# Last expert's w2 load, output buffering and the tail of SP-queue DMAs in a fused mixture-of-experts MLP

A Trainium2 kernel in Tile, reviewed for correctness before it was run.

## The reference

~~~python
import numpy as np
def setup_inputs():
    n_experts, capacity, hidden, expert_hidden = 8, 256, 512, 2048
    return {
        "x": np.random.randn(n_experts, capacity, hidden).astype(np.float32),
        "w1": np.random.randn(n_experts, hidden, expert_hidden).astype(np.float32),
        "w2": np.random.randn(n_experts, expert_hidden, hidden).astype(np.float32),
        "b1": np.random.randn(n_experts, expert_hidden).astype(np.float32),
        "b2": np.random.randn(n_experts, hidden).astype(np.float32),
    }
def reference(x: np.ndarray, w1: np.ndarray, w2: np.ndarray,
              b1: np.ndarray, b2: np.ndarray) -> np.ndarray:
    h = np.matmul(x, w1) + b1[:, np.newaxis, :]
    h = np.maximum(h, 0)
    return (np.matmul(h, w2) + b2[:, np.newaxis, :]).astype(np.float32)
import numpy as _np_drawn
_drawn = setup_inputs
def setup_inputs():
    _np_drawn.random.seed(5911908)
    return _drawn()
~~~

## The kernel before

This version passed the check below.

~~~python
from contextlib import ExitStack
import concourse.bass as bass
import concourse.tile as tile
from concourse import bass_utils, mybir
from concourse._compat import with_exitstack
@with_exitstack
def kernel_body(
    ctx: ExitStack,
    tc: tile.TileContext,
    x: bass.AP,
    w1: bass.AP,
    w2: bass.AP,
    b1: bass.AP,
    b2: bass.AP,
    out: bass.AP,
):
    nc = tc.nc
    fp32 = mybir.dt.float32
    fp16 = mybir.dt.float16
    E, T, H = x.shape
    M = w1.shape[2]
    P = 128
    nTB = T // P
    nKC = H // P
    nJ = M // P
    B = 32
    nB = P // B
    LAG = 3
    REUSED = {E - 2: 2, E - 1: 3}
    LATE = range(E - 2)
    PARTS = {E - 2: ((0, 25, False), (25, 121, True), (121, 128, False))}
    nXF32 = 2
    X_LOADS = {2: 2, 4: 4}
    def ordered(ins):
        return tc.keep_in_program_order(ins)
    singles = ctx.enter_context(tc.tile_pool(name="singles", bufs=1))
    w1_pool = ctx.enter_context(tc.tile_pool(name="w1", bufs=3))
    w2_pool = ctx.enter_context(tc.tile_pool(name="w2", bufs=3))
    w2t_pool = ctx.enter_context(tc.tile_pool(name="w2t", bufs=1))
    x_pool = ctx.enter_context(tc.tile_pool(name="xp", bufs=1))
    xT_pool = ctx.enter_context(tc.tile_pool(name="xTp", bufs=2))
    hT_pool = ctx.enter_context(tc.tile_pool(name="hT", bufs=LAG + 1))
    out_pool = ctx.enter_context(tc.tile_pool(name="outp", bufs=E - 2))
    psum_h = ctx.enter_context(tc.tile_pool(name="psum_h", bufs=3, space=bass.MemoryType.PSUM))
    psum_o = ctx.enter_context(tc.tile_pool(name="psum_o", bufs=2, space=bass.MemoryType.PSUM))
    ones1 = singles.tile([1, P], fp16)
    b2_sb = singles.tile([1, E * H], fp16)
    b1_rows = singles.tile([E * nB, M // nB], fp32)
    b1T = singles.tile([P, nJ * B + nB - 1], fp32)
    x16 = [None] * E
    xT = [None] * E
    w1_sb = [None] * E
    w2_sb = [None] * E
    hT = [None] * E
    results = []
    pending = {}
    def load_x(first, n):
        R = n * T // P
        t = x_pool.tile([P, R, H], fp16, tag=f"x{first}", name=f"x{first}")
        ordered(nc.gpsimd.dma_start(
            out=t, in_=x[first : first + n].rearrange("e (p r) h -> (e p) r h", r=R)
        ))
        for i in range(n):
            x16[first + i] = (t, i * (P // n), R)
    def load_w1(e):
        w1_sb[e] = w1_pool.tile([P, nKC, M], fp16, tag="w1", name="w1sb")
        ordered(nc.gpsimd.dma_start(
            out=w1_sb[e], in_=w1[e].rearrange("(p kc) m -> p kc m", kc=nKC)
        ))
    def load_w2(e):
        src = w2[e].rearrange("(p j) h -> p j h", j=nJ)
        w2_sb[e] = []
        t = w2_pool.tile([P, nJ, H], fp16, tag="w2", name="w2sb")
        ordered(nc.gpsimd.dma_start(out=t, in_=src))
        w2_sb[e].append((0, nJ, t))
    def load_w2_piece(e, lo, hi):
        t = w2t_pool.tile([P, hi - lo, H], fp16, tag=f"w2_{lo}", name=f"w2_{lo}")
        src = w2[e].rearrange("(p j) h -> p j h", j=nJ)
        ordered(nc.gpsimd.dma_start(out=t, in_=src[:, lo:hi, :]))
        if w2_sb[e] is None:
            w2_sb[e] = []
        w2_sb[e].append((lo, hi, t))
    def transposes(e):
        t, p0, R = x16[e]
        n = R // nTB
        xT[e] = xT_pool.tile([P, nKC, T], fp16, tag="xT", name="xT")
        for g in range(T // R // B):
            src = t[p0 + B * g : p0 + B * (g + 1)]
            for b in range(nB):
                block = src[:, :, b * (H // nB) : (b + 1) * (H // nB)].rearrange(
                    "p (n tb) (i kc) -> p tb kc n i", tb=nTB, kc=nKC)
                out = xT[e][b * B : (b + 1) * B].rearrange(
                    "p kc (tb g i n) -> p tb g kc n i", tb=nTB, i=B, n=n)
                if n == 1:
                    nc.vector.transpose(out=out[:, :, g, :, 0, :], in_=block[:, :, :, 0, :])
                    continue
                for tb in range(nTB):
                    nc.vector.transpose(out=out[:, tb, g], in_=block[:, tb])
    def first_product(e):
        hT[e] = hT_pool.tile([P, nJ, T], fp16, tag="hT", name="hT")
        for j in range(nJ):
            bias_at = j * B + e * nB + nB - 1
            ph = psum_h.tile([P, T], fp32, tag="ph", name="ph")
            for kc in range(nKC):
                ordered(nc.tensor.matmul(
                    out=ph,
                    lhsT=w1_sb[e][:, kc, :].rearrange("p (q j) -> p q j", j=nJ)[:, :, j],
                    rhs=xT[e][:, kc, :],
                    start=(kc == 0),
                    stop=(kc == nKC - 1),
                ))
            nc.scalar.activation(
                out=hT[e][:, j, :],
                in_=ph,
                func=mybir.ActivationFunctionType.Relu,
                bias=b1T[:, bias_at : bias_at + 1],
                scale=1.0,
            )
            if j == nJ // 2 and e + 1 < E:
                transposes(e + 1)
    def flush(e):
        dst, src = pending.pop(e)
        ordered(nc.gpsimd.dma_start(out=dst, in_=src))
    def store(e, po):
        if e in REUSED:
            out_sb = results[REUSED[e]]
        else:
            results.append(out_pool.tile([P, nTB, H], fp32, tag="out", name="out"))
            out_sb = results[e]
        nc.vector.tensor_copy(out=out_sb[:, 0, :], in_=po[0])
        nc.scalar.copy(out=out_sb[:, 1, :], in_=po[1])
        dst = out[e].rearrange("(p tb) h -> p tb h", tb=nTB)
        if e in LATE:
            pending[e] = (dst, out_sb)
            return
        for p0, p1, scalar in PARTS.get(e, ((0, P, False),)):
            (nc.scalar if scalar else nc.sync).dma_start(out=dst[p0:p1], in_=out_sb[p0:p1])
    def second_product(e):
        po = []
        for tb in range(nTB):
            t = psum_o.tile([P, H], fp32, tag=f"po{tb}", name=f"po{tb}")
            po.append(t)
            ordered(nc.tensor.matmul(
                out=t, lhsT=ones1, rhs=b2_sb[0:1, e * H : (e + 1) * H], start=True, stop=False,
            ))
        for lo, hi, t in w2_sb[e]:
            for tb in range(nTB):
                for j in range(lo, hi):
                    ordered(nc.tensor.matmul(
                        out=po[tb],
                        lhsT=hT[e][:, j, tb * P : (tb + 1) * P],
                        rhs=t[:, j - lo, :],
                        start=False,
                        stop=(j == nJ - 1),
                    ))
        store(e, po)
    x32 = []
    for e in range(nXF32):
        x32.append(out_pool.tile([P, nTB, H], fp32, tag="out", name="x32"))
        nc.sync.dma_start(out=x32[e], in_=x[e].rearrange("(p tb) h -> p tb h", tb=nTB))
    load_w1(0)
    ordered(nc.gpsimd.dma_start(
        out=b2_sb,
        in_=b2.rearrange("e h -> (e h)").rearrange("(o f) -> o f", o=1),
    ))
    ordered(nc.gpsimd.dma_start(out=b1_rows, in_=b1.rearrange("e (b i) -> (e b) i", b=nB)))
    nc.vector.memset(ones1, 1.0)
    for e in range(nXF32):
        t = x_pool.tile([P, nTB, H], fp16, tag=f"x{e}", name=f"x{e}")
        nc.vector.tensor_copy(out=t, in_=x32[e])
        x16[e] = (t, 0, nTB)
        if e == 0:
            transposes(e)
    for b in range(nB):
        nc.vector.transpose(
            out=b1T[b * B : (b + 1) * B, nB - 1 - b : nB - 1 - b + nJ * B],
            in_=b1_rows.rearrange("r (i j) -> r j i", j=nJ),
        )
    ring = []
    for s in range(1, E + LAG - 1):
        if s < E:
            if s in X_LOADS:
                ring.append((s - 2, load_x, (s, X_LOADS[s])))
            ring.append((s - 2, load_w1, (s,)))
        if s >= LAG:
            ring.append((s - 2, load_w2, (s - LAG,)))
    for lo, hi in ((0, 8), (8, 12), (12, 16)):
        ring.append((0, load_w2_piece, (E - 1, lo, hi)))
    for e in LATE:
        ring.append((e + LAG + 1, flush, (e,)))
    for s in range(E + LAG):
        while ring and ring[0][0] <= s:
            _, put, args = ring.pop(0)
            put(*args)
        if s < E:
            first_product(s)
        if s >= LAG:
            second_product(s - LAG)
    assert not ring and not pending
_INS = ['x', 'w1', 'w2', 'b1', 'b2']
_OUTS = [((8, 256, 512), 'float32')]
def kernel(**inputs):
    import numpy as _np
    import concourse.bacc as _bacc
    import concourse.tile as _tile
    from concourse import mybir as _mybir
    from concourse.bass_utils import run_bass_kernel_spmd as _run
    nc = _bacc.Bacc("TRN2", target_bir_lowering=False, num_devices=1)
    arrays, args = {}, []
    for name in _INS:
        a = _np.ascontiguousarray(inputs[name])
        if a.dtype.kind in "iu":
            a = a.astype(_np.int64)
        arrays[f"in_{name}_dram"] = a
        args.append(nc.dram_tensor(f"in_{name}_dram", a.shape, _mybir.dt.from_np(a.dtype), kind="ExternalInput").ap())
    for i, (shape, dtype) in enumerate(_OUTS):
        dt = _mybir.dt.from_np(_np.dtype(dtype))
        args.append(nc.dram_tensor(f"out_{i}_dram", shape, dt, kind="ExternalOutput").ap())
    with _tile.TileContext(nc) as tc:
        kernel_body(tc, *args)
    r = _run(nc, [arrays], core_ids=[0])
    got = tuple(r.results[0][f"out_{i}_dram"] for i in range(len(_OUTS)))
    return got[0]
~~~

## The change

The kernel runs eight experts' two-layer MLP, with the second product three steps behind the first and all weight loads on the GpSimd queue in a fixed order. This version puts the last expert's w2 into the common three-slot w2 pool, loaded in two halves so that its second product can start on the first half. The output pool grows to eight slots, so no result tile is reused by hand, and the last two experts store whole tiles from SP. After the last store, SP issues sixteen small DMAs of distinct sizes from x into a scratch tile.

~~~diff
--- before.py
+++ after.py
@@ -25,23 +25,21 @@
     nJ = M // P
     B = 32
     nB = P // B
     LAG = 3
-    REUSED = {E - 2: 2, E - 1: 3}
     LATE = range(E - 2)
-    PARTS = {E - 2: ((0, 25, False), (25, 121, True), (121, 128, False))}
+    PARTS = {}
     nXF32 = 2
     X_LOADS = {2: 2, 4: 4}
     def ordered(ins):
         return tc.keep_in_program_order(ins)
     singles = ctx.enter_context(tc.tile_pool(name="singles", bufs=1))
     w1_pool = ctx.enter_context(tc.tile_pool(name="w1", bufs=3))
     w2_pool = ctx.enter_context(tc.tile_pool(name="w2", bufs=3))
-    w2t_pool = ctx.enter_context(tc.tile_pool(name="w2t", bufs=1))
     x_pool = ctx.enter_context(tc.tile_pool(name="xp", bufs=1))
     xT_pool = ctx.enter_context(tc.tile_pool(name="xTp", bufs=2))
     hT_pool = ctx.enter_context(tc.tile_pool(name="hT", bufs=LAG + 1))
-    out_pool = ctx.enter_context(tc.tile_pool(name="outp", bufs=E - 2))
+    out_pool = ctx.enter_context(tc.tile_pool(name="outp", bufs=E))
     psum_h = ctx.enter_context(tc.tile_pool(name="psum_h", bufs=3, space=bass.MemoryType.PSUM))
     psum_o = ctx.enter_context(tc.tile_pool(name="psum_o", bufs=2, space=bass.MemoryType.PSUM))
     ones1 = singles.tile([1, P], fp16)
     b2_sb = singles.tile([1, E * H], fp16)
@@ -51,9 +49,8 @@
     xT = [None] * E
     w1_sb = [None] * E
     w2_sb = [None] * E
     hT = [None] * E
-    results = []
     pending = {}
     def load_x(first, n):
         R = n * T // P
         t = x_pool.tile([P, R, H], fp16, tag=f"x{first}", name=f"x{first}")
@@ -66,21 +63,13 @@
         w1_sb[e] = w1_pool.tile([P, nKC, M], fp16, tag="w1", name="w1sb")
         ordered(nc.gpsimd.dma_start(
             out=w1_sb[e], in_=w1[e].rearrange("(p kc) m -> p kc m", kc=nKC)
         ))
-    def load_w2(e):
+    def load_w2(e, pieces=((0, nJ),)):
         src = w2[e].rearrange("(p j) h -> p j h", j=nJ)
-        w2_sb[e] = []
-        t = w2_pool.tile([P, nJ, H], fp16, tag="w2", name="w2sb")
-        ordered(nc.gpsimd.dma_start(out=t, in_=src))
-        w2_sb[e].append((0, nJ, t))
-    def load_w2_piece(e, lo, hi):
-        t = w2t_pool.tile([P, hi - lo, H], fp16, tag=f"w2_{lo}", name=f"w2_{lo}")
-        src = w2[e].rearrange("(p j) h -> p j h", j=nJ)
-        ordered(nc.gpsimd.dma_start(out=t, in_=src[:, lo:hi, :]))
-        if w2_sb[e] is None:
-            w2_sb[e] = []
-        w2_sb[e].append((lo, hi, t))
+        w2_sb[e] = w2_pool.tile([P, nJ, H], fp16, tag="w2", name="w2sb")
+        for lo, hi in pieces:
+            ordered(nc.gpsimd.dma_start(out=w2_sb[e][:, lo:hi], in_=src[:, lo:hi]))
     def transposes(e):
         t, p0, R = x16[e]
         n = R // nTB
         xT[e] = xT_pool.tile([P, nKC, T], fp16, tag="xT", name="xT")
@@ -121,36 +110,37 @@
     def flush(e):
         dst, src = pending.pop(e)
         ordered(nc.gpsimd.dma_start(out=dst, in_=src))
     def store(e, po):
-        if e in REUSED:
-            out_sb = results[REUSED[e]]
-        else:
-            results.append(out_pool.tile([P, nTB, H], fp32, tag="out", name="out"))
-            out_sb = results[e]
+        out_sb = out_pool.tile([P, nTB, H], fp32, tag="out", name="out")
         nc.vector.tensor_copy(out=out_sb[:, 0, :], in_=po[0])
         nc.scalar.copy(out=out_sb[:, 1, :], in_=po[1])
         dst = out[e].rearrange("(p tb) h -> p tb h", tb=nTB)
         if e in LATE:
             pending[e] = (dst, out_sb)
             return
         for p0, p1, scalar in PARTS.get(e, ((0, P, False),)):
-            (nc.scalar if scalar else nc.sync).dma_start(out=dst[p0:p1], in_=out_sb[p0:p1])
+            ordered((nc.scalar if scalar else nc.sync).dma_start(out=dst[p0:p1], in_=out_sb[p0:p1]))
+        if e == E - 1:
+            marks = singles.tile([16, 16, P], fp32)
+            for m in range(1, 17):
+                ordered(nc.sync.dma_start(out=marks[:m, m - 1, : 8 * m], in_=x[0, :m, : 8 * m]))
     def second_product(e):
         po = []
         for tb in range(nTB):
             t = psum_o.tile([P, H], fp32, tag=f"po{tb}", name=f"po{tb}")
             po.append(t)
             ordered(nc.tensor.matmul(
                 out=t, lhsT=ones1, rhs=b2_sb[0:1, e * H : (e + 1) * H], start=True, stop=False,
             ))
-        for lo, hi, t in w2_sb[e]:
+        half = nJ // 2 if e == E - 1 else nJ
+        for lo in range(0, nJ, half):
             for tb in range(nTB):
-                for j in range(lo, hi):
+                for j in range(lo, lo + half):
                     ordered(nc.tensor.matmul(
                         out=po[tb],
                         lhsT=hT[e][:, j, tb * P : (tb + 1) * P],
-                        rhs=t[:, j - lo, :],
+                        rhs=w2_sb[e][:, j, :],
                         start=False,
                         stop=(j == nJ - 1),
                     ))
         store(e, po)
@@ -183,10 +173,9 @@
                 ring.append((s - 2, load_x, (s, X_LOADS[s])))
             ring.append((s - 2, load_w1, (s,)))
         if s >= LAG:
             ring.append((s - 2, load_w2, (s - LAG,)))
-    for lo, hi in ((0, 8), (8, 12), (12, 16)):
-        ring.append((0, load_w2_piece, (E - 1, lo, hi)))
+    ring.append((E + LAG - 3, load_w2, (E - 1, ((0, nJ // 2), (nJ // 2, nJ)))))
     for e in LATE:
         ring.append((e + LAG + 1, flush, (e,)))
     for s in range(E + LAG):
         while ring and ring[0][0] <= s:
~~~

## The check

The check is the build for the chip, then a run in the instruction-level simulator with its race detector on. The run must end, and the outputs must be finite and agree with the reference within bounds. The ways it can end:

A. it passes
B. a data race: two accesses to the same memory (SBUF, PSUM or DRAM) that nothing orders, a PSUM bank conflict among them
C. a semaphore race: a wait that different increments can meet, or an increment or clear that is not ordered with a wait and can change what the wait sees
D. deadlock or hang: instructions wait on each other for ever, whether the build finds the cycle, the simulator stops, or the run times out
E. NaN or inf turns up in an output or on the way
F. wrong values: finite, but they differ from the reference by more than the check allows
G. a read of memory that was never written or still holds another tile's data, or an access out of bounds
H. the build refuses the kernel: no space, an operand or instruction that the hardware rules do not allow, or a check of the builder such as low-precision accumulation
I. the chip stops the program with an error

## The review, before the run

**SBUF space.** This is the first risk, because `bufs=E` and `marks` add memory.
- Per partition, before: singles about 12.3 KiB, w1 48, w2 48, w2t 16, x 16, xT 4, hT 32, out 6×4 = 24, about 200 KiB in all.
- After: w2t loses 16 KiB, out gains 8, and `marks` at 16×128×4 B adds 8. The total is unchanged, so what fitted before still fits.
- PSUM is unchanged at 3 + 2×2 = 7 banks.

**Ring order and w2 slots.** `ring.append((E + LAG - 3, load_w2, ...))` has time 8 and stands ahead of the flushes.
- Step 7 therefore pops w2(6) and stops. Step 8 pops w2(7) and flushes 0 to 4, and step 9 pops flush 5.
- `pending[4]` is set in step 7 and `pending[5]` in step 8, so each `pop` finds its key. The closing assert holds.
- With three slots, w2(7) takes the slot of w2(4), whose last reader is second_product(4) in step 7.
- The GpSimd queue reads w2(4) [after sp1], w2(5) [sp2], w2(6) [sp3], w2(7) [sp4], flushes.
- The PE order is fp7, sp4, sp5, sp6, sp7. Each load waits only for a product three earlier, and sp4 needs only w2(4). There is no cycle.
- `w2_sb[7]` is assigned in step 8 and read in step 10.

**Two writers of one w2 tile.** Both halves are issued from GpSimd through `ordered`, so both come after the slot wait. They write disjoint `[:, lo:hi]` ranges, and Tile tracks each matmul's read against them. All 16 j rows are written before use.

**Second product.** For e = 7, `half` is 8, so the order is tb0 j0–7, tb1 j0–7, tb0 j8–15, tb1 j8–15.
- `po[0]` and `po[1]` are 2 KiB each and sit in different banks, so the two open accumulation groups do not clear each other's bits. The Trainium skill's PSUM page confines the clearing to one bank.
- The only `start=True` is the bias matmul, and `stop` falls on j = 15. Other experts use `half = 16` and run one pass.

**Output tiles.** Two x32 tiles and eight results share eight slots.
- The x32 tiles are released after `tensor_copy(out=t, in_=x32[e])`. No result therefore has to wait for a flush, even though flush 0 now comes as late as step 8.
- Each result tile is written whole by DVE (row 0) and ACT (row 1) before its DMA reads it.
- With `PARTS = {}`, experts 6 and 7 store partitions 0 to 128, so the whole output is covered.

**Marks.** `marks[:m, m - 1, : 8 * m]` uses at most 16 partitions, row 15 and 128 columns, which is in bounds.
- Each m has its own row, so the writes are disjoint. Source and destination are both `[m, 8m]` fp32, so no cast is asked of a hardware-generated DMA.
- Nothing reads `marks`, and x is only read. The unwritten bytes stay unread.
- `ordered` holds these DMAs behind the last store on SP.

**Semaphores.** SP now issues 2 + 2 + 16 = 20 DMAs, so Tile's eight hardware DMA semaphores are used again.
- The doubtful point is that DMA m has m partitions. By the Trainium skill's DMA page it can run on as few as one engine, so completions are not FIFO.
- The x32 waits are met long before any mark is issued: SP reaches the marks only after the DVE and ACT copies of expert 7.
- No compute instruction waits on a mark or a final store. The closing drain does, for full totals.
- The GpSimd side already issued more than eight DMAs over its eight semaphores in the passing version, so Tile handles such reuse.

**Numerics, layouts, transposes, bias.** These are untouched. The fp16 operands and the fp32 accumulation over j are as before.

The place that deserves the least trust is the tail of sixteen SP DMAs, for its semaphore reuse and for `ordered` on an engine where it was not used before.

A 93%, B 1%, C 1.5%, D 1.5%, E 0.3%, F 0.7%, G 0.5%, H 1.3%, I 0.2%

Forecast: A

## The result

The version passed the check. It also gave the right result on a Trainium2 chip.

## Which parts matter

Each of these was run through the same check:

- the change without its part at lines 39 to 43 (from `w2t_pool = ctx.enter_context(tc.tile_pool(name="w2t", bufs=1))`) of the kernel before: passed the check
- the change without its part at lines 137 to 148 (from `(nc.scalar if scalar else nc.sync).dma_start(out=dst[p0:p1], in_=out_s`) of the kernel before: was refused by the build ("ValueError: too many values to unpack (expected 3) /   line 204, in kernel: kernel_body(tc, *args) /   line 182, in kernel_body: second_product(s - LAG)")

## Why

The version passed. The ordering below is read from the code; the runs settle only some of it.

**The last expert's w2 slot.** `ring.append((E + LAG - 3, load_w2, ...))` has time 8 and stands behind w2(6) in the ring, which has time 7. It is popped in step 8 and is the third tile of tag "w2" after w2(4), so with three slots it needs the slot of w2(4). In code order, the holder second_product(4) is in step 7, before the waiter. The loads it needs, w2(4) the last of them, all went out earlier on the GpSimd queue, so no cycle forms. second_product(7) runs in step 10 and finds `w2_sb[7]` set. A load put after step 10 would leave `None` at `rhs=w2_sb[e][:, j, :]` (not run).

**Flushes behind that load.** The ring pops only from its head, so flushes 0 to 3, which came out in step 7 in the kernel before, now wait until step 8. Flush 4 still comes in step 8 and flush 5 in step 9. `pending[4]` is set in step 7 and `pending[5]` in step 8, so each `pending.pop(e)` finds its key.

**Output slots.** Ten tiles carry tag "out": two x32 and eight results. With `bufs=E`, six results can take new slots and two can take those of x32, so no result needs a flushed slot.

The run that kept the old pool lines, with `bufs=E - 2`, also passed. There the results of experts 6 and 7 have to wait for flushed slots. store(6) is in step 9, and the first five flushes come before it, in step 8. The eight slots are therefore not what makes the version pass.

**The second product in two halves.** The load and its reader had to change together. The run without lines 137 to 148 kept `for lo, hi, t in w2_sb[e]:` while `load_w2` already stored a bare tile, and the build refused it with "ValueError: too many values to unpack (expected 3)". That is an interface mismatch. Since it ended in the builder, it tells nothing about ordering or about the marks.

With the new loop, expert 7 leaves the group in po[0] open while po[1] accumulates. Each tile is 512 fp32 values, a full 2 KiB bank, and only the bias matmul has `start=True`. A `start` on the first matmul of each half would have dropped the earlier half's sum (not run). The kernel before already interleaved the two groups for expert 7, over three pieces, and passed.

**Space.** The w2t tiles took 8 + 4 + 4 = 16 KiB per partition. The output pool grows by 2 × 4 KiB and `marks` takes 16 × 128 × 4 B = 8 KiB, so the sum is unchanged.

**The marks.** `marks[:m, m - 1, : 8 * m]` gives each DMA its own row, within 16 partitions and 128 columns. The source is the input `x`, which nothing writes, and no instruction reads `marks`. No compute waits on these DMAs. The final store of expert 7 waits for its DVE and ACT copies, and the x32 casts come earlier on DVE.

**What stays open.** No run took the marks or the new `ordered(` around the stores out alone. The semaphores that Tile gave the twenty SP DMAs are not shown, nor is whether the first half of w2 really lets the product start sooner.

## On a chip

The run on the chip also gave the right result. Neither run shows in what order the small transfers complete: by the Trainium skill's DMA page (DMA: Bandwidth & Descriptors), a hardware-generated DMA uses up to 16 engines, a number set by the slowest dimension, not of size 1, of each side, and only the full count of 16 means that its data has landed. In the code, nothing reads what the sixteen marks write.

## The review in hindsight

The forecast was right. The deciding step was the trace of the ring: w2(7) "takes the slot of w2(4), whose last reader is second_product(4) in step 7", with every `pending` key shown to be set before its `pop`. Together with the unchanged space total and the single `start=True` per bank, this closed the likely failures.

The slot count was right, but it mattered less than its place suggests: the run with `bufs=E - 2` passed as well, because the flushes in step 8 come before store(6) in step 9. The review did not ask whether the larger pool was needed.

One detail was loose. "it can run on as few as one engine" was not worked out for the marks. The rule takes the slowest dimension that is not 1, so, if the instruction carries the shapes as written, for m from 2 to 16 that is m itself, which gives from 2 to 16 engines. The conclusion stands, since completions still need not come in order and no compute waits on a mark.

## What to carry to other kernels

When a load joins a pool that other loads share, count which earlier tile owns the slot it gets, and check that this tile's last reader precedes the load in code order and needs nothing queued behind it. In a queue popped only from its head, one entry with a late time holds back every entry after it that has an earlier time, so recheck each delayed entry's slots and keys. When a loader changes what it stores, change every reader with it: here the old loop over the new value was refused by the build.
